# A change to a kernel

A Trainium2 kernel in raw Bass. Each change is traced through the code before it is run; then its result is given, and at the end why.

## The inputs

From the reference program:

~~~python
D_MODEL = 1024
BATCH = 1
SEQ = 128
DEPTH = 1
DEC_BATCH = 1
DEC_SEQ = 2048
PAST_LEN = 256
GRID_W = 64
MIX_POOL = D_MODEL // 2
POOL_WINDOWS = (2, 4, 8, 16)
N_POOL_GROUPS = len(POOL_WINDOWS)
POOL_GROUP_CH = MIX_POOL // N_POOL_GROUPS
SSD_INNER = D_MODEL - MIX_POOL
SSD_HEAD_DIM = 64
SSD_HEADS = SSD_INNER // SSD_HEAD_DIM
SSD_GROUPS = 2
SSD_STATE = 128
CONV_K = 5
CHUNK = 128
CONV_DIM = SSD_INNER + 2 * SSD_GROUPS * SSD_STATE
D_IN_PROJ = MIX_POOL + SSD_INNER + CONV_DIM + 2 * SSD_HEADS
N_EXPERTS = 16
EXPERT_FF = D_MODEL
CAPACITY_FACTOR = 2
N_MOD = 6
POS_BASE = 10000.0
EPS = 1e-6
kernel_name = 'hybrid_pool_ssd_ec_diffusion_step'
~~~

The reference program's inputs, by name, type and shape:

~~~text
x_prompt: float32 [1, 128, 1024]
x_sample: float32 [1, 2048, 1024]
state_ssm_fwd: float32 [1, 1, 8, 64, 128]
state_ssm_bwd: float32 [1, 1, 8, 64, 128]
c: float32 [1, 1024]
c_ctx: float32 [1024]
norm_mix_g: float32 [1, 1024]
w_ada: float32 [1, 1024, 6144]
b_ada: float32 [1, 6144]
w_in: float32 [1, 1024, 2064]
pool_w: float32 [1, 4, 128, 128]
pool_scale: float32 [1, 512]
conv_w: float32 [1, 5, 1024]
conv_b: float32 [1, 1024]
a_log_fwd: float32 [1, 8]
a_log_bwd: float32 [1, 8]
dt_bias_fwd: float32 [1, 8]
dt_bias_bwd: float32 [1, 8]
d_skip: float32 [1, 8]
ssm_norm_g: float32 [1, 512]
w_out: float32 [1, 1024, 1024]
norm_ffn_g: float32 [1, 1024]
w_router: float32 [1, 1024, 16]
w_gate: float32 [1, 16, 1024, 1024]
w_up: float32 [1, 16, 1024, 1024]
w_down: float32 [1, 16, 1024, 1024]
final_norm_g: float32 [1024]
~~~

## The kernel

This version passes the check below. Parts that the changes do not touch are left out, as marked.

~~~python
from contextlib import ExitStack
import numpy as np
import concourse.bass as bass
from concourse import mybir
F32 = mybir.dt.float32
F32R = mybir.dt.float32r
BF16 = mybir.dt.bfloat16
I32 = mybir.dt.int32
U32 = mybir.dt.uint32
ALU = mybir.AluOpType
ACT = mybir.ActivationFunctionType
AX_X = mybir.AxisListType.X
# ... lines 13 to 17 left out
NT = T // P
# ... lines 19 to 32 left out
C_LAT, C_CTX, G_MIX, G_FFN, G_FIN, G_SSM, S_POOL, B_CONV, W_CONV = 0, 8, 16, 24, 32, 40, 44, 48, 56
# ... lines 34 to 36 left out
SH_A, SC_A, G_A, SH_M, SC_M, G_M = (n * KD for n in range(6))
# ... lines 38 to 40 left out
def over_tiles(eng, count, tasks, lead=2):
# ... lines 42 to 44 left out
    def step(t, b, j):
# ... lines 46 to 52 left out
    for t in range(lo):
        step(t, t % 2, t // 2)
    if hi > lo:
        with eng.Fori(lo // 2, hi // 2) as j:
            step(j * 2, 0, j)
            step(j * 2 + 1, 1, j)
    for t in range(hi, count + lag_most):
        if hi > lo or t >= lo:
            step(t, t % 2, t // 2)
# ... lines 62 to 69 left out
        self.eng, self.sem = eng, sem
# ... lines 71 to 88 left out
class Kit:
# ... lines 90 to 96 left out
    def sem(self, name):
        Kit.used.append(self.dma_sem(name))
# ... lines 99 to 111 left out
NB, NB_FIRST = 12, 4
STRIP = 32
CHUNK_TILES = (3, 3, 3, 4, 4)
CHUNK_LAST = tuple(sum(CHUNK_TILES[:m + 1]) - 1 for m in range(5))
CHUNKS = [(P * (CHUNK_LAST[m] + 1 - n), P * n) for m, n in enumerate(CHUNK_TILES)]
NM = len(CHUNKS)
def pieces(t0, n):
    if t0 < CTX:
        return [(0, CTX - t0, U_CTX + t0), (CTX - t0, n - (CTX - t0), U_LAT)]
    return [(0, n, U_LAT + t0 - CTX)]
# ... lines 122 to 127 left out
Z_AT = 10
def column_of(kind, n):
    return {"dt": 2048, "conv": 1024 + P * n, "z": 512 + P * n, "pool": P * n}[kind]
def slot_of(kind, n):
    return {"conv": 8 + n, "z": 4 + n, "pool": n}[kind]
def early_group(m, q):
    return NM * 0 + 4 * m + q
def steady_group(j, m):
    return 4 * NM + NM * j + m
def bank_of(s):
    return 5 + s % 3 if s < 4 * NM else (5, 6, 7, 0)[(s - 4 * NM) % 4]
# ... lines 139 to 143 left out
def early_order():
    events, turned = [], 2
    for m in range(NM):
        while turned < NT and turned <= CHUNK_LAST[m] + 1:
            events.append(("turn", turned))
            turned += 1
        for q in range(4):
            events.append(("product", m, q))
            if q == 2:
                events.append(("dt_turn", m))
            if m + 1 < NM and turned < NT and turned <= CHUNK_LAST[m + 1] + 1:
                events.append(("turn", turned))
                turned += 1
    return events
def front(nc, g, io):
    with ExitStack() as ctx:
# ... lines 160 to 169 left out
        for buf in range(3):
            if buf == 2:
                whalf = shared("whalf", [P, KD // 2, 512])
            whi.append(k.sb(f"whi{buf}", [P, KD, P], F32R))
            wraw.append(shared(f"wraw{buf}", [P, KD, P]))
            wlo.append(k.sb(f"wlo{buf}", [P, KD, P], F32R))
# ... lines 176 to 211 left out
        macro_done, u_done, dt_turned, dt_copied = sems("macro_done", "u_done", "dt_turned", "dt_copied")
        z_stored = k.dma_sem("z_stored")
        pads_zero, conv_chain, conv_done, silu_done = sems("pads_zero", "conv_chain", "conv_done", "silu_done")
        acc_stored, u_stored = k.dma_sems("acc_stored", 2), k.dma_sems("u_stored", 2)
# ... lines 216 to 220 left out
        late_stored = k.dma_sem("late_stored")
        w_in = io["w_in"][0].rearrange("(k p) n -> p k n", p=P)
        w_ada = io["w_ada"][0].rearrange("(k p) n -> p k n", p=P)
        mixed = io["mixed"]
# ... lines 225 to 248 left out
        def _(sp):
# ... lines 250 to 281 left out
            def load_half():
                nonlocal half
# ... lines 284 to 287 left out
                else:
                    sp.wait_ge(macro_done, 4 * NM)
# ... lines 290 to 292 left out
            for j, (kind, n) in enumerate(STEADY):
                if j < 2:
                    sp.wait_ge(macro_done, early_group(NM - 1, 1 + j) + 1)
                else:
                    sp.wait_ge(macro_done, steady_group(j - 1, 0))
                load_w(w_buffer(j), column_of(kind, n))
# ... lines 299 to 303 left out
                    load_half()
                    load_half()
            while half < NHALF:
                load_half()
            sp.wait_ge(z_stored, 16 * (NM + 1))
            sp.wait_ge(pmm_done, 20)
            sp.dma_start(acc[:, 0, U_CTX:U_CTX + CTX], mixed[4, :, 0:CTX]).then_inc(z_back, 16)
            sp.dma_start(acc[:, 0, U_LAT:U_END], mixed[4, :, CTX:T]).then_inc(z_back, 16)
        @block.gpsimd
        def _(pool):
            pool.memset(g.ident[:, :], 0.0).then_inc(ones_made, 1)
            pool.memset(g.ones[:, :], 1.0).then_inc(ones_made, 1)
            pool.memset(ones_row[:, :], 1.0).then_inc(ones_made, 1)
            pool.memset(g.eps[:, :], EPS).then_inc(ones_made, 1)
            pool.memset(scond[:, :, :], 0.0).then_inc(ones_made, 1)
            pool.wait_ge(ones_made, 5)
            pool.affine_select(out=g.ident[:, :], in_=g.ident[:, :], compare_op=ALU.not_equal, fill=1.0,
                               base=0, pattern=[[-1, P]], channel_multiplier=1).then_inc(consts_made, 1)
            pool.affine_select(out=g.tri_le[:, :], in_=g.ones[:, :], compare_op=ALU.is_ge, fill=0.0,
                               base=0, pattern=[[1, P]], channel_multiplier=-1).then_inc(consts_made, 1)
            pool.affine_select(out=g.tri_ge[:, :], in_=g.ones[:, :], compare_op=ALU.is_ge, fill=0.0,
                               base=0, pattern=[[-1, P]], channel_multiplier=1).then_inc(consts_made, 1)
            for b in range(2):
                for lo, hi in ((0, U_CTX), (U_CTX + CTX, U_LAT), (U_END, UW)):
                    pool.memset(u[:, b, lo:hi], 0.0).then_inc(pads_zero, 1)
            def store_x(i):
                if i == 0:
                    pool.wait_ge(x_loaded[0], 16)
                else:
                    pool.wait_ge(pos_added, i)
                pool.dma_start(io["resid"][P * i:P * i + P, :], xin[:, i % 2, :]).then_inc(xs_stored[i % 2], 16)
            def store_z(m):
                pool.wait_ge(u_done, early_group(m, 3) + 1)
                t0, n = CHUNKS[m]
                at = 0
                for n1 in ((CTX, n - CTX) if m == 0 else (n,)):
                    pool.dma_start(mixed[4, :, t0 + at:t0 + at + n1], zst[:, at:at + n1]).then_inc(z_stored, 16)
                    at += n1
            stored_z = 0
            for i in range(NT):
                store_x(i)
                if stored_z + 1 < NM and i == CHUNK_LAST[stored_z + 1]:
                    store_z(stored_z)
                    stored_z += 1
            store_z(NM - 1)
            def store(kind, n, b, src, sem, ready):
                s, v = ready
                pool.wait_ge(s, v)
                slot = slot_of(kind, n)
                pool.dma_start(mixed[slot, :, 0:CTX], src[:, b, U_CTX:U_CTX + CTX]).then_inc(sem, 16)
                pool.dma_start(mixed[slot, :, CTX:T], src[:, b, U_LAT:U_END]).then_inc(sem, 16)
            for t in range(8):
                store("conv", t, t % 2, acc, acc_stored[t % 2], (silu_done, t + 1))
            for p in range(3):
                store("pool", p, p % 2, u, u_stored[p % 2], (pool_evac, 5 * (p + 1)))
            store("z", 1, 0, u, u_stored[0], (u_done, steady_group(Z_AT, NM)))
# ... lines 360 to 373 stand in the diff
                b = i % 2
                pe.wait_ge(xn_done, i + 1)
                if i == 1:
                    pe.wait_ge(cols_copied, 3)
                if i >= 2:
                    pe.wait_ge(ht_act, i - 1)
                    pe.wait_ge(ht_dve, i - 1)
                for kk in range(KD):
                    ins = pe.transpose(ps_t[b][:, kk, :], xn[:, b, P * kk:P * kk + P], g.ident[:, :])
                ins.then_inc(xt_done, 1)
            def group(s, m, buf):
                t0, n = CHUNKS[m]
                r = bank_before(s)
                if r is not None:
                    pe.wait_ge(u_done, r + 1)
                out = bank_of(s)
                if buf is None:
                    for kk in range(KD):
                        for q, h in enumerate((hhi, hlo)):
                            mm = pe.matmul(ps[0:2 * HH, out, 0:n], dtw[:, kk, :], h[:, kk, t0:t0 + n],
                                           start=(kk == 0 and q == 0), stop=(kk == KD - 1 and q == 1))
                else:
                    for kk in range(KD):
                        for q, (wt, h) in enumerate(((whi, hhi), (whi, hlo), (wlo, hhi))):
                            mm = pe.matmul(ps[:, out, 0:n], wt[buf][:, kk, :], h[:, kk, t0:t0 + n],
                                           start=(kk == 0 and q == 0), stop=(kk == KD - 1 and q == 2))
                mm.then_inc(macro_done, 1)
            def dt_turn(m):
                pe.wait_ge(sel_made, 2)
                pe.wait_ge(u_done, early_group(m, 0) + 1)
                for q in range(CHUNK_TILES[m]):
                    i = CHUNKS[m][0] // P + q
                    mm = pe.matmul(ps_dt[:, HH * i:HH * i + HH], zst[0:2 * HH, P * q:P * q + P], sel_dt[:, :],
                                   start=True, stop=True)
                mm.then_inc(dt_turned, 1)
            def pool_products(p):
                pe.wait_ge(p_done, p + 1)
                for m, (n, uo) in enumerate(POOL_CHUNKS):
# ... lines 412 to 414 left out
                    pe.matmul(ps[:, 1 + x % 2, 0:n], poolw[:, p, :], acc[:, P_IN[p], uo:uo + n],
# ... lines 416 to 453 left out
            for what, *at in order:
                if what == "turn":
                    turn(at[0])
                elif what == "dt_turn":
                    dt_turn(at[0])
                else:
                    m, q = at
                    if q == 0:
                        pe.wait_ge(lo_done, CHUNK_LAST[m] + 1)
# ... lines 463 to 466 left out
                    group(early_group(m, q), m, q - 1 if q else None)
            h = 0
            for j, (kind, n) in enumerate(STEADY):
                pe.wait_ge(wlo_done[w_buffer(j)], w_count(j))
                for m in range(NM):
                    group(steady_group(j, m), m, w_buffer(j))
# ... lines 473 to 482 left out
        def _(act):
# ... lines 484 to 493 left out
            def spread(i):
                b = i % 2
                act.wait_ge(x_loaded[b], 16 * (i // 2) + 16)
                if i:
                    act.wait_ge(pos_added, i)
                if i >= 2:
                    act.wait_ge(xt_done, i - 1)
                    act.wait_ge(rstd_done, i - 1)
                act.activation(xn[:, b, :], xin[:, b, :], ACT.Square, accum_out=stat[:, b, 0:1]).then_inc(ssq_done, 1)
                act.wait_ge(ssq_done, i + 1)
                act.activation(stat[:, b, 1:2], stat[:, b, 0:1], ACT.Sqrt, bias=g.eps[:, 0:1], scale=1.0 / D
                               ).then_inc(std_done, 1)
            def split_x(i):
                b, v = i % 2, 0 if i == 0 else 1
                cols = slice(P * i, P * i + P)
                act.wait_ge(xt_done, i + 1)
                if i == 0:
                    act.wait_ge(mod_chain, 3)
                for kk in range(4):
                    ins = act.activation(ht[:, kk, cols], ps_t[b][:, kk, :], ACT.Identity,
                                         scale=g.scale_a[:, kk, v:v + 1], bias=g.mod[:, SH_A + kk, v:v + 1])
                ins.then_inc(ht_act, 1)
                act.wait_ge(ht_act, i + 1)
                act.wait_ge(ht_dve, i + 1)
                act.activation(hhi[:, :, cols], ht[:, :, cols], ACT.Copy).then_inc(hi_done, 1)
            def split_w(buf, nth):
                act.wait_ge(w_loaded[buf], 16 * nth)
                act.activation(whi[buf][:, :, :], wraw[buf][:, :, :], ACT.Copy).then_inc(whi_done[buf], 1)
            def copy_out(s, m, dst_u, func=ACT.Copy):
                act.wait_ge(macro_done, s + 1)
                for po, pn, uo in pieces(*CHUNKS[m]):
                    ins = act.activation(dst_u[:, uo:uo + pn], ps[:, bank_of(s), po:po + pn], func)
                ins.then_inc(u_done, 1)
            def early_out(m, q):
                s, n = early_group(m, q), CHUNKS[m][1]
                if q == 0:
                    if m:
                        act.wait_ge(z_stored, 16 * (m + 1))
                    act.wait_ge(macro_done, s + 1)
                    act.activation(zst[0:2 * HH, 0:n], ps[0:2 * HH, bank_of(s), 0:n], ACT.Copy).then_inc(u_done, 1)
                elif q == 3:
                    act.wait_ge(dt_turned, m + 1)
                    act.wait_ge(macro_done, s + 1)
                    act.activation(zst[:, 0:n], ps[:, bank_of(s), 0:n], ACT.Copy).then_inc(u_done, 1)
                else:
                    if m == 0:
                        act.wait_ge(pads_zero, 6)
                    copy_out(s, m, u[:, q - 1, :])
            spread(0)
# ... lines 543 to 572 stand in the diff
                act.wait_ge(conv_done, t + 1)
                act.activation(acc[:, t % 2, U_CTX:U_END], acc[:, t % 2, U_CTX:U_END], ACT.Silu).then_inc(silu_done, 1)
            def pool_out(p):
                for m, (n, uo) in enumerate(POOL_CHUNKS):
                    x = 5 * p + m
                    act.wait_ge(pmm_done, x + 1)
                    act.activation(u[:, p % 2, uo:uo + n], ps[:, 1 + x % 2, 0:n], ACT.Copy,
                                   scale=g.cols[:, S_POOL + p:S_POOL + p + 1]).then_inc(pool_evac, 1)
            def row_out(n):
                act.wait_ge(half_done, 2 * n + 2)
                if n:
                    act.wait_ge(row_turned, n)
# ... lines 585 to 604 stand in the diff
                    act.wait_ge(conv_done, 7 + n)
                elif kind == "pool":
                    act.wait_ge(u_stored[n % 2], 32)
                else:
                    act.wait_ge(u_stored[(n + 1) % 2], 64 + 32 * (n // 3))
                for m in range(NM):
                    copy_out(steady_group(j, m), m, u[:, j % 2, :], ACT.Silu if kind == "z" else ACT.Copy)
                    if m == 3 and 1 <= j <= NB - NB_FIRST:
                        row_out(j - 1)
                if kind == "conv":
                    conv_silu(n - 1)
                if kind == "z" and n == 2:
                    act.wait_ge(z_back, 32)
                    act.activation(acc[:, 0, U_CTX:U_END], acc[:, 0, U_CTX:U_END], ACT.Silu).then_inc(z_silu, 1)
        @block.vector
        def _(dve):
            dve.wait_ge(consts_made, 1)
            dve.tensor_reduce(sel, g.ident[:, :].rearrange("p (s w) -> p w s", w=STRIP)[:, 0:2, :], AX_X, ALU.add
                              ).then_inc(sel_made, 1)
            dve.tensor_tensor(sel_dt[:, :], g.ident[0:2 * HH, 0:HH], g.ident[0:2 * HH, HH:2 * HH], ALU.add).then_inc(sel_made, 1)
            dve.wait_ge(pcol_loaded, 32)
            def place(i):
                b = i % 2
                if i == 0:
                    return
                dve.wait_ge(x_loaded[b], 16 * (i // 2) + 16)
                dve.wait_ge(pos_loaded[b], 32 * ((i + 1) // 2))
                dve.tensor_tensor(xin[:, b, 0:512], xin[:, b, 0:512], prow[:, b, :], ALU.add)
                dve.tensor_tensor(xin[:, b, 512:D], xin[:, b, 512:D], pcol[:, :], ALU.add).then_inc(pos_added, 1)
            def scale(i):
                b = i % 2
                dve.wait_ge(std_done, i + 1)
                dve.reciprocal(stat[:, b, 2:3], stat[:, b, 1:2]).then_inc(rstd_done, 1)
                dve.wait_ge(rstd_done, i + 1)
                dve.tensor_scalar(xn[:, b, :], xin[:, b, :], stat[:, b, 2:3], None, ALU.mult).then_inc(xn_done, 1)
            def modulate(i):
                b, v = i % 2, 0 if i == 0 else 1
                cols = slice(P * i, P * i + P)
                dve.wait_ge(xt_done, i + 1)
                for kk in range(4, KD):
                    ins = dve.tensor_scalar(ht[:, kk, cols], ps_t[b][:, kk, :], g.scale_a[:, kk, v:v + 1],
                                            g.mod[:, SH_A + kk, v:v + 1], ALU.mult, ALU.add)
                ins.then_inc(ht_dve, 1)
            def low(i):
                cols = slice(P * i, P * i + P)
                dve.wait_ge(hi_done, i + 1)
                dve.tensor_tensor(hlo[:, :, cols], ht[:, :, cols], hhi[:, :, cols].bitcast(F32), ALU.subtract
                                  ).then_inc(lo_done, 1)
            def split_w(buf, nth):
                dve.wait_ge(whi_done[buf], nth)
                dve.tensor_tensor(wlo[buf][:, :, :], wraw[buf][:, :, :], whi[buf][:, :, :].bitcast(F32),
                                  ALU.subtract).then_inc(wlo_done[buf], 1)
            place(0)
            scale(0)
            place(1)
            scale(1)
# ... lines 661 to 666 stand in the diff
                              bada[:, 0:4 * NB_FIRST].rearrange("p (n m) -> p n m", n=NB_FIRST).unsqueeze(3)
                              .broadcast_to([P, NB_FIRST, 4, 2]), ALU.add).then_inc(mod_chain, 1)
            dve.wait_ge(mod_chain, 1)
            gains = g.cols[:, G_MIX:G_MIX + 8].unsqueeze(2).broadcast_to([P, KD, 2])
            dve.tensor_tensor(g.scale_a[:, :, :], g.mod[:, SC_A:SC_A + 8, :], gains, ALU.mult).then_inc(mod_chain, 1)
# ... lines 672 to 678 stand in the diff
                low(i - 2)
                if i < NT:
                    scale(i)
                if 4 <= i < 7:
                    split_w(i - 4, 1)
            chain = Chain(dve, conv_chain)
            def conv(t):
                b = t % 2
                chain.start(t)
                dve.wait_ge(u_done, early_group(NM - 1, 1 + t) + 1 if t < 2 else steady_group(t - 2, NM))
                if t == 0:
                    dve.wait_ge(xt_done, NT)
                    for n in range(2):
                        dve.wait_ge(xs_stored[n], 16 * ((NT + 1 - n) // 2))
                if t >= 2:
                    dve.wait_ge(acc_stored[b], 32 * (t // 2))
                out = acc[:, b, U_CTX:U_END]
                chain.link(dve.tensor_scalar(out, u[:, b, U_CTX - 2:U_END - 2], g.cols[:, W_CONV + t:W_CONV + t + 1],
                                             g.cols[:, B_CONV + t:B_CONV + t + 1], ALU.mult, ALU.add))
                for q in range(1, 5):
                    at = W_CONV + 8 * q + t
                    ins = dve.scalar_tensor_tensor(out, u[:, b, U_CTX + q - 2:U_END + q - 2], g.cols[:, at:at + 1], out,
                                                   ALU.mult, ALU.add)
                    if q < 4:
                        chain.link(ins)
                ins.then_inc(conv_done, 1)
                chain.end(t)
            def pooling(p):
                b, win = p % 2, WINDOWS[p]
                def link(ins):
                    pool_links[0] += 1
                    ins.then_inc(pool_chain, 1)
                    dve.wait_ge(pool_chain, pool_links[0])
                dve.wait_ge(u_done, steady_group(POOL_AT + p, NM))
                if p == 0:
                    dve.wait_ge(acc_stored[0], 128)
                    dve.wait_ge(acc_stored[1], 128)
# ... lines 716 to 719 left out
                while 2 * half < win:
# ... lines 721 to 737 left out
            def add_mod(n):
                dve.wait_ge(row_turned, n + 1)
                at = 4 * (NB_FIRST + n)
                dve.tensor_tensor(g.mod[:, at:at + 4, :], ps_mod[:, :, :],
                                  bada[:, at:at + 4].unsqueeze(2).broadcast_to([P, 4, 2]), ALU.add).then_inc(mod_added, 1)
            pool_links = [0]
            split_w(0, 2)
            conv(0)
            split_w(1, 2)
            conv(1)
            for j, (kind, n) in enumerate(STEADY):
                if 1 <= j < NS_COL - 1:
                    split_w(w_buffer(j + 1), w_count(j + 1))
                if 0 <= j - 2 < NB - NB_FIRST:
                    add_mod(j - 2)
                if kind == "conv":
                    conv(n)
                elif kind == "pool":
# ... lines 756 to 768 left out
def decays(nc, g, io):
    with ExitStack() as ctx:
# ... lines 771 to 796 left out
        def _(act):
# ... lines 798 to 800 left out
            act.activation(e[:, :, :], mag[:, :, :], ACT.Exp, scale=-1.0).then_inc(exp_done, 1)
            for n, (_, dst) in enumerate(rows):
# ... lines 803 to 811 left out
        def _(pe):
            for n, (col, _) in enumerate(rows):
# ... lines 814 to 861 left out
def back_states(nc, g, io):
    N = NT - 2
    with ExitStack() as ctx:
# ... lines 865 to 880 left out
        mixed = io["mixed"]
        block = ctx.enter_context(nc.Block())
        @block.gpsimd
        def _(pool):
            pool.wait_ge(settled, 1)
            def store(n, b, j):
                if first_tiles(n, 1):
                    pool.wait_ge(st_copied, 2)
                else:
                    hold(pool, settled, (h_done, n))
                pool.dma_start(io["back"][bass.ds(n, 1), :, :].rearrange("o p c -> (o p) c"), hb[:, b, :]
                               ).then_inc(hb_stored[b], 16)
            over_tiles(pool, N + 1, [(store, 0)])
# ... lines 894 to 896 left out
        def _(sp):
            sp.nop().then_inc(settled, 1)
            for d, name in enumerate(("state_ssm_fwd", "state_ssm_bwd")):
                sp.dma_start(st[:, d, :, :], io[name][0, 0].rearrange("(a h) d n -> (h d) a n", a=4)).then_inc(st_loaded, 16)
            def load(n, b, j):
                if not first_tiles(n, 2):
                    hold(sp, settled, (turned, n - 1))
                sp.dma_start(xb[:, b, :, :], mixed[8:14, :, bass.ds(n * -P + 16 * P, P)].rearrange("s p t -> p s t")
# ... lines 905 to 969 left out
def mixer(nc, g, io):
    with ExitStack() as ctx:
# ... lines 972 to 976 left out
        xt, zt = k.sb("xt", [P, 512]), k.sb("zt", [P, 2, 512])
        xe = k.sb("xe", [P, 2, 512])
        xk = k.sb("xk", [P, 512])
        bt, cbt = k.sb("bt2", [P, 256]), k.sb("cbt", [P, 256])
        ex = k.sb("ex", [P, 4, 512])
        y, y2 = k.sb("y", [P, 512]), k.sb("y2", [P, 512])
        y3, hd = k.sb("y3", [P, 512]), k.sb("hd", [P, 512])
        yn = k.sb("yn", [P, 512])
        mhi, mlo = k.sb("mhi", [P, KD, P], F32R), k.sb("mlo", [P, KD, P], F32R)
        wohi, wolo = k.sb("wohi", [P, KD, D], F32R), k.sb("wolo", [P, KD, D], F32R)
        stg = k.sb("stg", [P, 2, D])
        wr = k.sb("wr", [P, KD, NE])
        o = k.sb("o", [P, D])
        xr, xn = k.sb("xr", [P, 2, D]), k.sb("xn2", [P, 2, D])
        h2t = k.sb("h2t", [P, KD, P])
        sy, sx = k.sb("sy", [P, 8]), k.sb("sx", [P, 8])
        sto = k.sb("sto", [P, 2, 512])
        b0, b1, b2 = k.ps("b0", [P, 512]), k.ps("b1", [P, 512]), k.ps("b2", [P, 512])
        b34 = k.ps("b34", [P, 2, 512])
        b5 = k.ps("b5", [P, 512])
        b67 = k.ps("b67", [P, 2, 512])
        S = {}
        for name in ("settled3", "wr_loaded", "wo_hi", "wo_lo", "tb_done", "turned2", "cb_done", "xt_done2", "zt_done",
                     "bt_done2", "cbt_done", "quad_done", "exp_done2", "xd_done", "xk_done", "m_sum", "m_done", "ymm_done",
                     "s_done2", "hf_done", "hd_done", "x_turned", "diag_done", "comb_chain", "comb_done", "yssq", "yln", "yr0", "ynewt", "yn_done",
                     "yt_done", "yt_copied", "mhi_done", "mlo_done", "o_done", "res_chain", "resid_done", "xssq", "xln",
                     "xr0", "xnewt", "xn_done2", "xt2_done", "h2_act", "h2_dve", "r_done", "logits_done",
                     "zero_made", "so_mm", "so_copied", "so_turned", "so_out", "out_stored"):
            S[name] = k.sem(name)
        hb_loaded = k.sems("hb_loaded", 2)
        mt_loaded, xs_loaded = k.sems("mt_loaded", 2), k.sems("xs_loaded", 2)
        wo_loaded = k.sems("wo_loaded", 2)
        xr_stored, xn_stored = k.dma_sems("xr_stored", 2), k.dma_sems("xn_stored", 2)
        so_stored = k.dma_sem("so_stored")
        w_out = io["w_out"][0].rearrange("(k p) n -> p k n", p=P)
        mixed = io["mixed"]
        block = ctx.enter_context(nc.Block())
# ... lines 1014 to 1019 stand in the diff
                    hold(sp, S["settled3"], (S["mlo_done"], i - 1), (S["ymm_done"], i - 1), (S["resid_done"], i - 1))
                sp.dma_start(mt[:, b, :, :], mixed[:, :, tile_cols(i)].rearrange("s p t -> p s t")).then_inc(mt_loaded[b], 16)
                sp.dma_start(xs[:, b, :], io["resid"][tile_cols(i), :]).then_inc(xs_loaded[b], 16)
                if not first_tiles(i, 1):
                    sp.dma_start(hb[:, b, :], io["back"][bass.ds(i * -1 + 16, 1), :, :].rearrange("o p c -> (o p) c")
                                 ).then_inc(hb_loaded[b], 16)
            def load_w(i, b, j):
                if first_tiles(i, 1):
                    for kk in range(KD):
                        if kk >= 2:
                            sp.wait_ge(S["wo_lo"], kk - 1)
                        sp.dma_start(stg[:, kk % 2, :], w_out[:, kk, :]).then_inc(wo_loaded[kk % 2], 16)
            over_tiles(sp, NT, [(load, 0), (load_w, 1)])
        @block.gpsimd
        def _(pool):
            pool.wait_ge(S["settled3"], 1)
            pool.memset(g.hf[:, 0, :], 0.0).then_inc(S["zero_made"], 1)
            def skip(i, b, j):
                pool.wait_ge(S["xt_done2"], i + 1)
                if not first_tiles(i, 1):
                    pool.wait_ge(S["comb_done"], i)
                dsk = per_head(g.rows[:, R_DSKIP:R_DSKIP + H])
                pool.tensor_tensor(heads(xk[:, :]), heads(xt[:, :]), dsk, ALU.mult).then_inc(S["xk_done"], 1)
            def store(i, b, j):
                hold(pool, S["settled3"], (S["resid_done"], i + 1))
                pool.dma_start(io["x2"][tile_cols(i), :], xr[:, b, :]).then_inc(xr_stored[b], 16)
                hold(pool, S["settled3"], (S["xn_done2"], i + 1))
                pool.dma_start(io["normed"][tile_cols(i), :], xn[:, b, :]).then_inc(xn_stored[b], 16)
                if first_tiles(i, 1):
                    pool.wait_ge(S["so_out"], 2)
                    for d, name in enumerate(("new_fwd", "new_bwd")):
                        pool.dma_start(io[name][0, 0].rearrange("(a h) d n -> (h d) a n", a=4),
                                       sto[:, d, :].rearrange("p (a n) -> p a n", a=4)).then_inc(so_stored, 16)
            over_tiles(pool, NT, [(skip, 0), (store, 1)])
            pool.wait_ge(so_stored, 32)
            for s in (xr_stored, xn_stored):
                pool.wait_ge(s[0], 16 * ((NT + 1) // 2))
                pool.wait_ge(s[1], 16 * (NT // 2))
        @block.tensor
        def _(pe):
# ... lines 1060 to 1096 left out
            def scan(i, b, j):
# ... lines 1098 to 1127 left out
                if first_tiles(i, 1):
# ... lines 1129 to 1133 left out
                    for d, src in enumerate((y2, o)):
# ... lines 1135 to 1142 left out
            def project(i, b, j):
# ... lines 1144 to 1150 left out
                for half in range(2):
                    for kk in range(KD):
                        for q, (a, w) in enumerate(((mhi, wohi), (mhi, wolo), (mlo, wohi))):
# ... lines 1154 to 1173 left out
        def _(act):
# ... lines 1175 to 1180 left out
            def copies(i, b, j):
# ... lines 1182 to 1184 left out
                for half, src in enumerate((g.da_hi, g.da_lo)):
# ... lines 1186 to 1219 left out
            def root(i, s, n, ready, ssq, lnd, r0):
                act.wait_ge(S[ssq], i + 1)
                act.activation(s[:, 1:2], s[:, 0:1], ACT.Ln, bias=g.eps[:, 0:1], scale=1.0 / n).then_inc(S[lnd], 1)
                act.wait_ge(S[lnd], i + 1)
                act.activation(s[:, 2:3], s[:, 1:2], ACT.Exp, scale=-0.5).then_inc(S[r0], 1)
# ... lines 1225 to 1232 left out
            def high(i, b, j):
                act.wait_ge(S["yt_done"], i + 1)
                for a in range(4):
                    ins = act.activation(mt[:, b, 4 + a, :], b5[:, P * a:P * a + P], ACT.Copy,
                                         scale=g.cols[:, G_SSM + a:G_SSM + a + 1])
# ... lines 1238 to 1246 left out
            def modulate(i, b, j):
                w = 0 if first_tiles(i, 1) else 1
                act.wait_ge(S["xt2_done"], i + 1)
                if not first_tiles(i, 1):
                    act.wait_ge(S["r_done"], i)
                for kk in range(4):
                    ins = act.activation(h2t[:, kk, :], b67[:, 0, P * kk:P * kk + P], ACT.Identity,
                                         scale=g.scale_m[:, kk, w:w + 1], bias=g.mod[:, SH_M + kk, w:w + 1])
                ins.then_inc(S["h2_act"], 1)
# ... lines 1256 to 1258 left out
            over_tiles(act, NT, [(copies, 0), (first_exps, 0), (modulate, 2), (y_root, 1), (last_exps, 0), (high, 1),
                                 (logits_out, 2), (copy_x, 0), (more_copies, 0), (high_w, 0), (x_root, 1)])
        @block.vector
        def _(dve):
# ... lines 1263 to 1329 left out
            def modulate(i, b, j):
                w = 0 if first_tiles(i, 1) else 1
                dve.wait_ge(S["xt2_done"], i + 1)
                if not first_tiles(i, 1):
                    dve.wait_ge(S["r_done"], i)
                for kk in range(4, KD):
                    ins = dve.tensor_scalar(h2t[:, kk, :], b67[:, 1, P * (kk - 4):P * (kk - 4) + P],
                                            g.scale_m[:, kk, w:w + 1], g.mod[:, SH_M + kk, w:w + 1], ALU.mult, ALU.add)
                ins.then_inc(S["h2_dve"], 1)
# ... lines 1339 to 1343 left out
            def low(i, b, j):
                dve.wait_ge(S["mhi_done"], i + 1)
                dve.tensor_tensor(mlo[:, :, :], mt[:, b, 0:KD, :], mhi[:, :, :].bitcast(F32), ALU.subtract
                                  ).then_inc(S["mlo_done"], 1)
# ... lines 1348 to 1365 left out
            over_tiles(dve, NT, [(low, 1), (weigh_x, 0), (mask_products, 0), (low_w, 0), (decay_state, 0),
                                 (residual, 1), (combine_first, 0), (scale_x, 1), (combine, 0), (modulate, 1), (scale_y, 0)])
NV = 5
BITS = 30
STEP = 2
# ... lines 1371 to 1374 left out
def selection(nc, g, io):
    assert CAP_C == 16
    with ExitStack() as ctx:
# ... lines 1378 to 1478 left out
        def _(dve):
# ... lines 1480 to 1518 left out
            for n in range(NROUND):
                low = BITS - STEP * (n + 1)
# ... lines 1521 to 1531 left out
                link(dve.tensor_scalar(inc[:, :], digit[:, :], float(1 << low), None, ALU.mult))
# ... lines 1533 to 1561 left out
def experts(nc, g, io):
    with ExitStack() as ctx:
# ... lines 1564 to 1620 left out
        def _(pool):
            pool.wait_ge(settled, 1)
            def gather(e):
                waits = [(idx_done, e + 1)]
                if not first_tiles(e, 1):
                    waits.append((xin_done, e * 8))
# ... lines 1627 to 1631 left out
            def scatter(e, a):
                waits = [(yo_done, e * 6 + (2 * a + 2))]
                if not first_tiles(e, 1):
                    waits.append((added, e * 48))
# ... lines 1636 to 1652 left out
        def _(pe):
# ... lines 1654 to 1683 left out
            def product(dst, c, m, rhi, rlo, hidden_from=None):
                cols = slice(P * m, P * m + P)
                for kk in range(KD):
                    if hidden_from is not None:
                        pe.wait_ge(hlo_done, hidden_from + (kk + 1))
                    for q, (w, r) in enumerate(((whi, rhi), (whi, rlo), (wlo, rhi))):
# ... lines 1690 to 1693 left out
            def body(e, first, left):
                pe.wait_ge(xlo_done, e + 1)
                for ft in range(KD):
                    for kind in range(2):
                        c = 2 * (ft // 2) + kind
                        bank = (2 * ft + kind) % 4
                        if ft < 2:
                            if not first:
                                pe.wait_ge(yt_done, e * 8 + (2 * ft + kind - 3))
                        else:
                            pe.wait_ge((silu_done, hid_done)[kind], e * 8 + (ft - 1))
# ... lines 1705 to 1738 left out
        def _(act):
# ... lines 1740 to 1746 left out
            def rows_in(e, kk):
                act.wait_ge(xin_done, e * 8 + (kk + 1))
                act.activation(xf[:, kk, 0:CAP_L], ps_x[:, 0, 0:CAP_L], ACT.Identity,
                               scale=g.scale_m[:, kk, 1:2], bias=g.mod[:, SH_M + kk, 1:2])
                act.activation(xf[:, kk, CAP_L:ROWS], ps_x[:, 0, CAP_L:ROWS], ACT.Identity,
                               scale=g.scale_m[:, kk, 0:1], bias=g.mod[:, SH_M + kk, 0:1]).then_inc(xf_act, 1)
# ... lines 1753 to 1894 left out
def final(nc, g, io):
    with ExitStack() as ctx:
# ... lines 1897 to 1915 left out
        def _(pool):
            pool.wait_ge(settled, 1)
            def store(i, b, j):
                hold(pool, settled, (out_done, i + 1))
                dst = io["y_prompt"][0] if first_tiles(i, 1) else io["y_sample"][0][tile_cols(i - 1), :]
                pool.dma_start(dst, xo[:, b, :]).then_inc(stored[b], 16)
            over_tiles(pool, NT, [(store, 0)])
# ... lines 1923 to 1931 left out
        def _(act):
            act.wait_ge(row_done, 1)
            act.activation(fg[:, :], ps_row[:, :], ACT.Copy).then_inc(fg_done, 1)
            def spread(i, b, j):
                act.wait_ge(x_loaded[b], 16 * j + 16)
                if not first_tiles(i, 2):
                    act.wait_ge(rstd_done, i - 1)
                act.activation(junk[:, :], xi[:, b, :], ACT.Square, accum_out=st[:, b, 0:1]).then_inc(ssq_done, 1)
                act.wait_ge(ssq_done, i + 1)
                act.activation(st[:, b, 1:2], st[:, b, 0:1], ACT.Sqrt, bias=g.eps[:, 0:1], scale=1.0 / D).then_inc(std_done, 1)
            over_tiles(act, NT, [(spread, 0)])
        @block.vector
        def _(dve):
            dve.wait_ge(fg_done, 1)
            def scale(i, b, j):
                dve.wait_ge(std_done, i + 1)
                dve.reciprocal(st[:, b, 2:3], st[:, b, 1:2]).then_inc(rstd_done, 1)
                dve.wait_ge(rstd_done, i + 1)
                if not first_tiles(i, 2):
                    dve.wait_ge(stored[b], 16 * j)
                dve.scalar_tensor_tensor(xo[:, b, :], xi[:, b, :], st[:, b, 2:3], fg[:, :], ALU.mult, ALU.mult
                                         ).then_inc(out_done, 1)
            over_tiles(dve, NT, [(scale, 0)])
# ... lines 1955 to 1996 left out
def shape_constants():
# ... lines 1998 to 2002 left out
    for gi, w in enumerate(WINDOWS):
# ... lines 2004 to 2008 left out
def kernel(**inputs):
# ... lines 2010 to 2013 left out
    for name, a in list(inputs.items()) + list(shape_constants().items()):
        a = np.ascontiguousarray(a)
        arrays[f"in_{name}"] = a
        io[name] = nc.dram_tensor(f"in_{name}", a.shape, mybir.dt.from_np(a.dtype), kind="ExternalInput").ap()
    for name, shape in (("mixed", (MIXC, P, T)), ("resid", (T, D)), ("normed", (T, D)),
                        ("x2", (T, D)), ("back", (NT - 1, P, 512))):
        io[name] = nc.dram_tensor(name, shape, F32, kind="Internal").ap()
    outs = ("y_prompt", "y_sample", "new_fwd", "new_bwd")
    for name, (shape, _) in zip(outs, _OUTS):
        io[name] = nc.dram_tensor(f"out_{name}", shape, F32, kind="ExternalOutput").ap()
# ... lines 2024 to 2026 left out
~~~

## The check

Each version is built for the chip and then run in the instruction-level simulator with its race detector on. The run must end, and the outputs must be finite and agree with the reference within bounds. A version can fail by a data race, a semaphore race, a deadlock, NaN or inf, wrong values, a read of memory that it has not written, or a refusal by the build. The simulator fills memory that was never written with NaN and refuses most reads of bytes that still belong to an earlier tile.

## Change 1, to the kernel above

~~~diff
--- before.py
+++ after.py
@@ -360,14 +360,15 @@
             store("pool", 3, 1, u, u_stored[1], (pool_evac, 20))
             store("z", 2, 1, u, u_stored[1], (u_done, steady_group(Z_AT + 1, NM)))
             store("z", 0, 0, acc, late_stored, (z_silu, 1))
-            store("z", 3, 0, u, u_stored[0], (u_done, steady_group(Z_AT + 2, NM)))
+            for m, (t0, n) in enumerate(CHUNKS):
+                pool.wait_ge(u_done, steady_group(Z_AT + 2, m) + 1)
+                for po, pn, uo in pieces(t0, n):
+                    pool.dma_start(mixed[slot_of("z", 3), :, t0 + po:t0 + po + pn], u[:, 0, uo:uo + pn]).then_inc(u_stored[0], 16)
             for b in range(2):
                 pool.wait_ge(xs_stored[b], 16 * ((NT + 1 - b) // 2))
                 pool.wait_ge(acc_stored[b], 32 * 4)
-            pool.wait_ge(z_stored, 16 * (NM + 1))
-            pool.wait_ge(u_stored[0], 32 * 4)
-            pool.wait_ge(u_stored[1], 32 * 3)
-            pool.wait_ge(late_stored, 32)
+            g.mixed_stored = [(z_stored, 16 * (NM + 1)), (u_stored[0], 32 * 3 + 16 * (NM + 1)), (u_stored[1], 32 * 3),
+                              (late_stored, 32)]
         @block.tensor
         def _(pe):
             def turn(i):
@@ -543,30 +544,31 @@
             spread(1)
             act.wait_ge(dtw_loaded, 16)
             act.activation(dtw[:, :, 0:HH], dtraw[:, :, HH:2 * HH], ACT.Copy).then_inc(whi_done[3], 1)
+            spread(2)
+            spread(3)
             for n in range(NB_FIRST):
                 act.wait_ge(block_done, n + 1)
                 act.activation(mod_row[:, n, :], ps[:, 4 + n, :], ACT.Copy).then_inc(block_copied, 1)
-            step, waiting = 2, []
-            def steps(upto):
-                nonlocal step
-                while step <= min(upto, NT + 1):
-                    split_x(step - 2)
-                    if step < NT:
-                        spread(step)
-                    if 4 <= step < 7:
-                        split_w(step - 4, 1)
-                    step += 1
+            waiting = []
+            split_x(0)
+            split_x(1)
             for what, *at in order:
                 if what == "turn":
-                    steps(at[0] + 1)
+                    i = at[0]
+                    for group in waiting:
+                        early_out(*group)
+                    waiting = []
+                    split_x(i)
+                    if i + 2 < NT:
+                        spread(i + 2)
+                    if i < 5:
+                        split_w(i - 2, 1)
                 elif what == "product":
-                    m, q = at
-                    if q == 0:
-                        steps(CHUNK_LAST[m] + 2)
-                    if waiting:
-                        early_out(*waiting.pop())
-                    waiting.append((m, q))
-            early_out(*waiting.pop())
+                    waiting.append(at)
+            for group in waiting:
+                if group == [NM - 1, 3]:
+                    split_w(0, 2)
+                early_out(*group)
             act.wait_ge(dt_turned, NM)
             act.activation(g.dt_raw[:, :, :].rearrange("p i h -> p (i h)"), ps_dt, ACT.Copy).then_inc(dt_copied, 1)
             def conv_silu(t):
@@ -585,20 +587,19 @@
                 else:
                     act.wait_ge(z_stored, 16 * (NM + 1))
                 act.activation(zst[:, :], ps_block, ACT.Copy).then_inc(row_copied, 1)
-            split_w(0, 2)
             for j, (kind, n) in enumerate(STEADY):
+                if kind == "pool" and n >= 2:
+                    pool_out(n - 2)
+                if kind == "z" and n == 1:
+                    pool_out(2)
+                if kind == "z" and n == 2:
+                    pool_out(3)
                 if j + 1 < NS_COL:
                     split_w(w_buffer(j + 1), w_count(j + 1))
                 if kind == "conv" and j == 0:
                     conv_silu(0)
                 if kind == "pool" and n == 0:
                     conv_silu(7)
-                if kind == "pool" and n >= 2:
-                    pool_out(n - 2)
-                if kind == "z" and n == 1:
-                    pool_out(2)
-                if kind == "z" and n == 2:
-                    pool_out(3)
                 if kind == "conv":
                     act.wait_ge(conv_done, n - 1)
                 elif kind == "pool" and n < 2:
@@ -661,6 +662,9 @@
             dve.wait_ge(whi_done[3], 1)
             dve.tensor_tensor(dtw[:, :, HH:2 * HH], dtraw[:, :, HH:2 * HH], dtw[:, :, 0:HH].bitcast(F32),
                               ALU.subtract).then_inc(wlo_done[3], 1)
+            for i in (2, 3):
+                place(i)
+                scale(i)
             dve.wait_ge(mod_turned, 1)
             dve.tensor_tensor(g.mod[:, 0:4 * NB_FIRST, :].rearrange("p (n m) w -> p n m w", n=NB_FIRST),
                               ps[:, 4:8, 0:8].rearrange("p n (m w) -> p n m w", w=2),
@@ -672,7 +676,10 @@
             dve.wait_ge(mod_chain, 2)
             dve.tensor_tensor(g.scale_a[:, :, :], g.scale_a[:, :, :], gains, ALU.add).then_inc(mod_chain, 1)
             dve.wait_ge(mod_chain, 3)
-            for i in range(2, NT + 2):
+            for i in range(2):
+                modulate(i)
+                low(i)
+            for i in range(4, NT + 2):
                 modulate(i - 2)
                 if i < NT:
                     place(i)
@@ -1014,6 +1021,8 @@
         @block.sync
         def _(sp):
             sp.nop().then_inc(S["settled3"], 1)
+            for sem, value in g.mixed_stored:
+                sp.wait_ge(sem, value)
             sp.dma_start(wr[:, :, :], io["w_router"][0].rearrange("(k p) e -> p k e", p=P)).then_inc(S["wr_loaded"], 16)
             def load(i, b, j):
                 if not first_tiles(i, 2):
~~~

### Trace

1. The hunks in order.
 - Pool: the z 3 store is split by chunk, 16 per piece on `u_stored[0]`; the final waits on `z_stored`, `u_stored` and `late_stored` become the list `g.mixed_stored`.
 - ACT: `spread(2)`, `spread(3)` move ahead of the `mod_row` copies; the `steps` helper goes; each "turn" event now drains `waiting`, then runs `split_x(i)`, `spread(i + 2)`, `split_w(i - 2, 1)`; `split_w(0, 2)` moves before the last `early_out`.
 - ACT steady loop: the `pool_out` calls move ahead of `split_w`.
 - DVE: `place`/`scale` of 2 and 3 move before the `mod_turned` wait; `modulate`/`low` of 0 and 1 stand alone; the loop starts at 4.
 - Mixer SP: waits on `g.mixed_stored`.

2. Store of z 3. `pieces` gives two pieces for the chunk with t0 = 0 and one for each of the other four, so 6 DMAs, 96 counts. Earlier stores on `u_stored[0]` are pool 0, pool 2 and z 1: 3 × 32 = 96. The total 192 equals `32 * 3 + 16 * (NM + 1)`. Each wait `steady_group(Z_AT + 2, m) + 1` is met by the ACT copy of that chunk. The count agrees.

3. Does anything read SBUF or `mixed` before the moved waits? The z stores read `u`, `acc` and `zst`, whose storage a later phase may take once `front` ends; previously the pool waited first. `back_states` reads `mixed[8:14]`, the conv slots, still covered by the retained `acc_stored` waits. Whether `decays`, `back_states` or `selection` tiles take the bytes of `u`, and whether these semaphores survive until `mixer`, is decided in left-out lines. This stays an open risk.

4. Moved spreads. `spread(2)` waits `xt_done >= 1`, `spread(3)` waits `xt_done >= 2`, with `pos_added` 2 and 3. DVE now runs `place(2)`, `scale(2)`, `place(3)`, `scale(3)` before `mod_turned`, so `pos_added` and `rstd_done` are supplied without the mod row. `scale(2)` writes `xn[:, 0, :]` only after `std_done` 3, which ACT posts after `xt_done >= 1`, so the transpose of tile 0 has read that slot. The place of the PE's first two turns among the ada products is in left-out lines.

5. `split_x(0)` waits `mod_chain` 3 and `ht_dve` 1. DVE runs `modulate(0)`, then `low(0)` on `hi_done` 1, then `modulate(1)`, `low(1)`. ACT runs `split_x(0)`, `split_x(1)`. The two alternate without a cycle.

6. Event order from `early_order`. `CHUNK_LAST` is (2, 5, 8, 12, 16). For m = 0: turns 2, 3; product (0,0); turn 4; product (0,1); turn 5; product (0,2); dt_turn 0; turn 6 (6 <= 5 + 1); product (0,3). For m = 1: product (1,0); turn 7; and so on.

7. The new ACT trips over that order, taking `order` to be this list on both queues.
 - turn 2: `split_x(2)`, `spread(4)`, `split_w(0,1)`.
 - turn 3: `split_x(3)`, `spread(5)`, `split_w(1,1)`.
 - turn 4: `early_out(0,0)`, `split_x(4)`, `spread(6)`, `split_w(2,1)`.
 - turn 5: `early_out(0,1)`, `split_x(5)`, `spread(7)`.
 - turn 6: `early_out(0,2)`, `split_x(6)`, `spread(8)`.
 - turn 7: `early_out(0,3)`, `early_out(1,0)`, `split_x(7)`, `spread(9)`.
 PE product (0,0) needs `lo_done` 3, from `split_x(2)` and `low(2)`, both ahead of it. Turn 4 on PE needs `ht_act` 3, also ahead. These trips run.

8. Can `spread(8)` be met before `early_out(0,3)`? It waits `act.wait_ge(x_loaded[b], 16 * (i // 2) + 16)` = `x_loaded[0] >= 80`, the fifth load into `xin[:, 0, :]`, tile 8. That slot held tile 6, and `store_x(6)` reads it: `pool.dma_start(io["resid"][P * i:P * i + P, :], xin[:, i % 2, :])`. A load of tile 8 is safe only after `xs_stored[0]` reaches 64. The SP load lines are left out, but that semaphore reports the read finished.

9. When does the pool issue `store_x(6)`? Its loop runs `store_x(5)`, then tests `i == CHUNK_LAST[stored_z + 1]`: 5 equals `CHUNK_LAST[1]`, so `store_z(0)` comes before `store_x(6)`. `store_z(0)` starts with `pool.wait_ge(u_done, early_group(m, 3) + 1)`, that is `u_done >= 4`. At turn 6 the increments are `early_out` (0,0), (0,1), (0,2): `u_done` is 3. The fourth is `early_out(0,3)`, which ACT reaches only in turn 7.

10. The circle: ACT stands in `spread(8)` for tile 8; the load stands for `xs_stored[0]` 64; the pool stands in `store_z(0)` for `u_done` 4; `u_done` 4 stands behind ACT's `spread(8)`. The Trainium skill says that ScalarE's queue is strict FIFO, so ACT cannot step past. DVE cannot help: `place(8)` waits on the same load.

11. Was this order safe before? In the old code turn 6 called `steps(7)`, ending with `spread(7)`. Product (0,3) then ran `early_out(0,2)`, product (1,0) ran `early_out(0,3)`, and only turn 7 called `steps(8)` with `spread(8)`. So `u_done` 4 preceded `spread(8)`. The new code looks one tile further ahead and drains `waiting` only at turns, which swaps the two. Tile 7 does not trip it: its slot needs `store_x(5)`, issued before `store_z(0)`.

12. Remaining places. At the end `waiting` holds (3,3) and (4,0) to (4,3); `at` is a list, so `group == [NM - 1, 3]` matches. `split_w(0, 2)` before `early_out(4,3)` needs the W load that SP issues at `macro_done >= early_group(4, 1) + 1`; product (4,1) was the last early use of `whi[0]`. The moved `pool_out` calls add no new wait of their own.

13. Weighing: the cycle of step 10 does not depend on timing, given that the tile 8 load waits for its slot's store. If that left-out line had no such wait, the same place would be a race on `xin`. The early release in step 3 is only possible and comes later. The forecast is that the run stops with ACT in `spread(8)` and the pool in `store_z(0)`.

Verdict before the run: it deadlocks (chance of passing: 4 in 100).

### Result

The version deadlocked.

~~~text
DeadlockException: Deadlock detected!
simulate(): machine quiescent with 5 timeline(s) still parked — deadlock:
  Core 0: SP waits for PL, PL waits for ACT, ACT waits for SP.
  The program has branches, so an instruction said to be still to come may never run.
  Core 0: SP is stuck at I-110 (EventSemaphore, just before kernel.py:260): front_xs_stored0 (Sem120) is 48 and must be >= 64. PL I-253 (DMACopy, kernel.py:334) would add 16, but comes 2 instructions after I-250, where PL is stuck; 5 more instructions would add to it.
  Core 0: PL is stuck at I-250 (DMACopy, kernel.py:340): front_u_done (Sem145) is 3 and must be >= 4. ACT I-3057 (Activation, kernel.py:538) would add 1, but comes 5 instructions after I-3050, where ACT is stuck; 81 more instructions would add to it.
  Core 0: ACT is stuck at I-3050 (EventSemaphore, just before kernel.py:503): front_x_loaded0 (Sem115) is 64 and must be >= 80. SP I-111 (DMACopy, kernel.py:260) would add 16, but comes 1 instruction after I-110, where SP is stuck; 4 more instructions would add to it.
  Core 0: DVE is stuck at I-3629 (EventSemaphore, just before kernel.py:633): front_x_loaded0 (Sem115) is 64 and must be >= 80. SP I-111 (DMACopy, kernel.py:260) would add 16, but comes 1 instruction after I-110, where SP is stuck; 4 more instructions would add to it.
  Core 0: PE is stuck at I-637 (EventSemaphore, just before kernel.py:383): front_xn_done (Sem126) is 8 and must be >= 9. DVE I-3637 (TensorScalarPtr, kernel.py:640) would add 1, but comes 5 instructions after I-3629, where DVE is stuck; 8 more instructions would add to it.
~~~

## Trying a fix

Step 10 names the circle: `front_xs_stored0` 48 of 64, `front_u_done` 3 of 4, `front_x_loaded0` 64 of 80. `spread(11)` at turn 9 would repeat it with `store_z(1)`. Issuing each `store_z` one tile later frees both loads and keeps the change's lookahead; `store_z(3)` then follows the loop.

~~~diff
--- before.py
+++ after.py
@@ -343,8 +343,9 @@
             for i in range(NT):
                 store_x(i)
-                if stored_z + 1 < NM and i == CHUNK_LAST[stored_z + 1]:
+                if stored_z + 1 < NM and i == CHUNK_LAST[stored_z + 1] + 1:
                     store_z(stored_z)
                     stored_z += 1
-            store_z(NM - 1)
+            for m in range(stored_z, NM):
+                store_z(m)
             def store(kind, n, b, src, sem, ready):
                 s, v = ready
~~~

`store_z` 0, 1 and 2 now follow `store_x` 6, 9 and 13. They block tiles 9, 12 and 16, whose spreads come at turns 7, 10 and 14, after `early_out(m, 3)`. Waits for `z_stored` 32, 48, 64 and 80 are still supplied, because the stores ahead need only tiles already within reach. The six z DMAs keep their count. The main risk is the one left open in step 3: storage or semaphores reused before `mixer` waits. Chance of passing: 68 in 100.

The patched version passed the check.

The pass confirms that the cycle is gone and bears out the recounted waits; the patched version was not run on a chip. The patch cures the fault and keeps the change's lookahead. "Issuing each `store_z` one tile later" holds for three only: `store_z(3)` already followed `store_x(16)`, and `store_z(4)` stays last. Given up is a little earliness of stores 0 to 2. The circle forecast at `spread(11)` was not run alone.

## Why change 1 failed

The deciding rule comes from the code: each queue stands at an unmet wait, and nothing behind that wait on the same queue can supply it. What protected the Pool test before was the old order on ACT: product (1,0) issued `early_out(0,3)` before turn 7 reached `spread(8)`. A chip would hang too, as the same in-order waits close the cycle; not run.

The trace in hindsight. Steps 8 to 10 decided it, and they hold. Step 11's account of the earlier order also recounts correctly. Step 7 closes its list of turns 2 to 7 with "These trips run", which is false for the last two: ACT stops in turn 6 at `spread(8)` and never reaches turn 7, as steps 8 to 10 then show. Step 8 rested on the left-out SP load, step 4 on the left-out place of PE's first turns, and step 7 on `order` being the printed list; the message shows that load's wait, and PE reaching the wait for tile 8. Step 3's doubt about the early release of the store waits is not settled by the deadlock itself, but the patched version keeps that part of the change and passed with the race detector on, which settles it for the simulator only.

To carry over. When a change makes one queue look a tile further ahead, trace which store frees that tile's slot and whether the storing queue first waits for something the looking-ahead queue issues later.
